# A change to a kernel

A Trainium2 kernel in Tile for eight cores. Each change is traced through the code before it is run; then its result is given, and at the end why.

## The inputs

From the reference program:

~~~python
D_MODEL = 1024
BATCH = 1
SEQ = 512
DEPTH = 1
LRU_WIDTH = D_MODEL
LRU_BLOCKS = 8
LRU_BLOCK_W = LRU_WIDTH // LRU_BLOCKS
LRU_CONV = 4
LRU_C = 8.0
HG_EXPAND = 128
HG_HEADS = D_MODEL // HG_EXPAND
HG_KDIM = HG_HEADS * HG_EXPAND
HG_VHEAD = D_MODEL // HG_HEADS
HG_VDIM = HG_HEADS * HG_VHEAD
HG_CHUNK = 32
D_FF = 2816
FFN_CONV = 3
EPS = 1e-6
IN_SPLITS = (LRU_WIDTH, LRU_WIDTH, HG_KDIM, HG_KDIM, HG_VDIM, HG_VDIM, D_MODEL, D_MODEL)
D_IN = LRU_WIDTH * 2 + HG_KDIM * 2 + HG_VDIM * 2 + D_MODEL * 2
kernel_name = "hybrid_rglru_hgrn2_convffn"
_drawn_inputs = setup_float32
def setup_float32(seed: int = 0) -> dict:
    key = jax.random.key(0)
    ks = jax.random.split(key, 24)
    f32 = jnp.float32
    def nrm(k, shape, fan_in):
        return jax.random.normal(k, shape, f32) * (fan_in ** -0.5)
    def gain(k, shape):
        return 1.0 + 0.02 * jax.random.normal(k, shape, f32)
    def bias(k, shape):
        return 0.02 * jax.random.normal(k, shape, f32)
    u = jax.random.uniform(ks[9], (DEPTH, LRU_WIDTH), f32, 0.9, 0.999)
    s = u ** (1.0 / LRU_C)
    lru_lambda = jnp.log(s) - jnp.log1p(-s)
    return {
        "x": jax.random.normal(ks[0], (BATCH, SEQ, D_MODEL), f32),
        "norm_pre_mix": gain(ks[1], (DEPTH, D_MODEL)),
        "w_in": nrm(ks[2], (DEPTH, D_MODEL, D_IN), D_MODEL),
        "conv_a_w": nrm(ks[3], (DEPTH, LRU_CONV, LRU_WIDTH), LRU_CONV),
        "conv_a_b": bias(ks[4], (DEPTH, LRU_WIDTH)),
        "lru_wa": nrm(ks[5], (DEPTH, LRU_BLOCKS, LRU_BLOCK_W, LRU_BLOCK_W), LRU_BLOCK_W),
        "lru_ba": bias(ks[6], (DEPTH, LRU_WIDTH)),
        "lru_wx": nrm(ks[7], (DEPTH, LRU_BLOCKS, LRU_BLOCK_W, LRU_BLOCK_W), LRU_BLOCK_W),
        "lru_bx": bias(ks[8], (DEPTH, LRU_WIDTH)),
        "lru_lambda": lru_lambda,
        "hg_lb_logits": 0.1 * jax.random.normal(ks[10], (DEPTH + 1, HG_KDIM), f32),
        "hg_norm_g": gain(ks[11], (DEPTH, HG_VDIM)),
        "w_branch_a": nrm(ks[12], (DEPTH, LRU_WIDTH, D_MODEL), LRU_WIDTH),
        "w_branch_b": nrm(ks[13], (DEPTH, HG_VDIM, D_MODEL), HG_VDIM),
        "w_out": nrm(ks[14], (DEPTH, D_MODEL, D_MODEL), D_MODEL),
        "norm_post_mix": gain(ks[15], (DEPTH, D_MODEL)),
        "norm_pre_ffn": gain(ks[16], (DEPTH, D_MODEL)),
        "w_up": nrm(ks[17], (DEPTH, D_MODEL, 2 * D_FF), D_MODEL),
        "conv_f_w": nrm(ks[18], (DEPTH, FFN_CONV, 2 * D_FF), FFN_CONV),
        "conv_f_b": bias(ks[19], (DEPTH, 2 * D_FF)),
        "w_down": nrm(ks[20], (DEPTH, D_FF, D_MODEL), D_FF),
        "norm_post_ffn": gain(ks[21], (DEPTH, D_MODEL)),
    }
def setup_float32(seed=0):
    import zlib
    import numpy as np
    out = dict(_drawn_inputs(seed))
    spreads = {}
    factors = {'lru_ba': 64.0,
     'lru_bx': 44.114,
     'hg_norm_g': 4.029,
     'norm_post_mix': 3.454,
     'norm_pre_ffn': 3.422,
     'conv_f_b': 3.471,
     'norm_post_ffn': 16.291}
    for name, (base, spread) in spreads.items():
        noise = np.random.default_rng([zlib.crc32(name.encode()), seed]).standard_normal(out[name].shape)
        drawn = base * np.exp(spread * noise) if base else spread * noise
        out[name] = __import__('jax').numpy.asarray(drawn.astype(out[name].dtype))
    for name, factor in factors.items():
        out[name] = (out[name] * factor).astype(out[name].dtype)
    return out
def setup_inputs():
    return {k: jnp.asarray(v).astype(jnp.bfloat16) for k, v in setup_float32(0).items()}
~~~

## The kernel

This version passes the check below.

~~~python
import math
from concourse import mybir
import concourse.bass as bass
BF = mybir.dt.bfloat16
F32 = mybir.dt.float32
A = mybir.ActivationFunctionType
ALU = mybir.AluOpType
ET = mybir.EngineType
EPS = 1e-6
G8 = [list(range(8))]
FF = 2816
FC = FF // 8
AXES = ("core_a", "core_b", "hbm")
def input_shard_spec():
    return {
        "conv_a_w": (None, None, AXES),
        "conv_a_b": (None, AXES),
        "lru_wa": (None, AXES, None, None),
        "lru_ba": (None, AXES),
        "lru_wx": (None, AXES, None, None),
        "lru_bx": (None, AXES),
        "lru_lambda": (None, AXES),
        "hg_lb_logits": (None, AXES),
        "hg_norm_g": (None, AXES),
        "w_branch_a": (None, None, AXES),
    }
def kernel(tc, ins, outs):
    nc = tc.nc
    out = outs[0]
    with tc.sbuf_pool(name="sb", bufs=1) as sb, tc.psum_pool(name="psA", bufs=3) as pA, tc.psum_pool(
        name="psB", bufs=5
    ) as pB, tc.sbuf_pool(name="rg", bufs=15) as rg, tc.sbuf_pool(name="rb", bufs=12) as rb_:
        pid = nc.sync.partition_id()
        with tc.manual_schedule(engines={ET.PE, ET.Activation, ET.DVE, ET.Pool, ET.SP}):
            _body(nc, tc, ins, out, sb, rg, rb_, pA, pB, pid)
def _body(nc, tc, ins, out, sb, rg, rb_, pA, pB, pid):
    act, dve, pool, pe, sp = nc.scalar, nc.vector, nc.gpsimd, nc.tensor, nc.sync
    def S(name, shape, dt=F32, tag=None):
        if tag is None and dt == F32 and math.prod(shape[1:]) == 512:
            return rg.tile(shape, dt, name=name, tag="ring")
        if tag is None and dt == BF and math.prod(shape[1:]) == 512 and name not in ("ones", "att_sb", "kT0", "kT1"):
            return rb_.tile(shape, dt, name=name, tag="ringb")
        if tag is None:
            return sb.tile(shape, dt, name=name)
        return sb.tile(shape, dt, name=name, tag=tag)
    def PA(name, shape, dt=F32):
        return pA.tile(shape, dt, name=name, tag="A")
    def PB(name, shape, dt=F32):
        return pB.tile(shape, dt, name=name, tag="B")
    x = ins["x"][0]
    xt = S("xt", [128, 4, 1024], BF, tag="xt")
    pr = S("pr", [11, 128], BF)
    dve.memset(pr[:], 0.0)
    prgx = S("prgx", [8, 128], BF)
    act.dma_start(out=prgx[:], in_=ins["norm_pre_mix"][0].rearrange("(k p) -> k p", p=128))
    act.dma_start(out=pr[0:4, :], in_=ins["conv_a_w"][0])
    act.dma_start(out=pr[4:5, :], in_=ins["conv_a_b"][:, :])
    act.dma_start(out=pr[5:6, :], in_=ins["lru_ba"][:, :])
    act.preload_act_table_set("natural_log_exp_and_others")
    xv = x.rearrange("(i p) c -> p i c", p=128)
    for h in range(2):
        sp.dma_start(out=xt[:, :, h * 512 : h * 512 + 512], in_=xv[:, :, h * 512 : h * 512 + 512])
    w_in = ins["w_in"][0]
    wga = S("wga", [128, 8, 8, 128], BF, tag="wgt")
    wg = {g: wga[:, g] for g in range(8)}
    chain = []
    def dep(d, on, why):
        tc.add_manual_dep(
            d.ins, on.ins.name,
            mybir.DependencyInfo(mybir.DependencyClass.Sync, mybir.DependencyReason.DATA), reason=why,
        )
    def paced(dma, depth, gate=None):
        chain.append(dma)
        if depth and len(chain) > depth:
            dep(dma, chain[-1 - depth], "pace")
        if gate is not None:
            dep(dma, gate, "gate")
        return dma
    def load_w(g, h0=0, h1=8):
        paced(sp.dma_start(
            out=wg[g][:, h0:h1],
            in_=w_in[h0 * 128 : h1 * 128, bass.ds(pid * 128 + g * 1024, 128)].rearrange("(k p) c -> p k c", p=128),
        ), 0)
    load_w(0, 0, 4)
    load_w(0, 4, 8)
    load_w(3)
    lwa = S("lwa", [128, 128], BF)
    lwx = S("lwx", [128, 128], BF)
    load_w(2)
    sp.dma_start(out=lwa[:], in_=ins["lru_wa"][0, 0])
    sp.dma_start(out=lwx[:], in_=ins["lru_wx"][0, 0])
    for g in (4, 1, 5, 7, 6):
        load_w(g)
    w_a = S("w_a", [128, 8, 128], BF)
    sp.dma_start(out=w_a[:], in_=ins["w_branch_a"][0].rearrange("(k p) c -> p k c", p=128))
    xm = S("xm", [64, 1024], BF)
    sp.dma_start(out=xm[:], in_=x[bass.ds(pid * 64, 64), :])
    w_b = S("w_b", [128, 8, 1024], BF, tag="wb")
    w_o = S("w_o", [128, 8, 1024], BF)
    for h in range(8):
        paced(sp.dma_start(out=w_b[:, h], in_=ins["w_branch_b"][0, h * 128 : h * 128 + 128]), 5)
    w_ov = ins["w_out"][0].rearrange("(k p) c -> p k c", p=128)
    for h in range(2):
        paced(sp.dma_start(out=w_o[:, h * 4 : h * 4 + 4, 0:512], in_=w_ov[:, h * 4 : h * 4 + 4, 0:512]), 5)
    w_up = S("w_up", [128, 8, 2, FC], BF, tag="wgt")
    prc = S("prc", [24, 128], BF)
    dve.memset(prc[:], 0.0)
    def load_prc():
        for v in range(2):
            o = pid * FC + v * FF
            for j in range(2):
                sp.dma_start(
                    out=prc[v * 6 + j * 3 : 3 + v * 6 + j * 3, :], in_=ins["conv_f_w"][0, :, bass.ds(o + j * 128, 128)]
                )
            sp.dma_start(out=prc[12 + v * 3 : 15 + v * 3, 0:96], in_=ins["conv_f_w"][0, :, bass.ds(o + 256, 96)])
            sp.dma_start(
                out=prc[18 + v * 3 : 20 + v * 3, :],
                in_=ins["conv_f_b"][0, bass.ds(o, 256)].rearrange("(j p) -> j p", p=128),
            )
            sp.dma_start(out=prc[20 + v * 3 : 21 + v * 3, 0:96], in_=ins["conv_f_b"][:, bass.ds(o + 256, 96)])
    load_prc()
    def load_late(gate):
        for h in range(4):
            paced(
                sp.dma_start(out=w_o[:, h * 2 : h * 2 + 2, 512:1024], in_=w_ov[:, h * 2 : h * 2 + 2, 512:1024]), 4,
                gate if h == 0 else None,
            )
    def load_up(v, gate=None):
        for h in range(2):
            paced(sp.dma_start(
                out=w_up[:, h * 4 : h * 4 + 4, v],
                in_=ins["w_up"][0, h * 512 : h * 512 + 512, bass.ds(pid * FC + v * FF, FC)].rearrange(
                    "(k p) c -> p k c", p=128
                ),
            ), 4, gate)
            gate = None
    w_d = [S(f"w_d{j}", [128, 8, 1024], BF, tag="wb" if j == 0 else None) for j in range(3)]
    wdv = ins["w_down"][0].rearrange("(r q) c -> q r c", q=FC)
    FT = [(0, 128), (128, 128), (256, 96)]
    def load_wd(js, gate=None, h0=0, h1=4):
        for j in js:
            o, n = FT[j]
            for h in range(h0, h1):
                paced(
                    sp.dma_start(out=w_d[j][0:n, h * 2 : h * 2 + 2], in_=wdv[o : o + n, h * 2 : h * 2 + 2, :]), 3, gate
                )
                gate = None
    ident = S("ident", [128, 128], BF)
    pool.memset(ident[:], 1.0)
    pool.affine_select(
        out=ident[:], in_=ident[:], pattern=[[1, 128]], compare_op=ALU.is_equal, fill=0.0, base=0, channel_multiplier=-1
    )
    for dst, n in (
        (pr[6:7, :], ins["lru_bx"][:, :]), (pr[7:8, :], ins["lru_lambda"][:, :]), (pr[8:10, :], ins["hg_lb_logits"][:, :]),
        (pr[10:11, :], ins["hg_norm_g"][:, :]),
    ):
        pool.dma_start(out=dst, in_=n)
    pr2 = S("pr2", [24, 128], BF)
    for i, n in enumerate(("norm_post_mix", "norm_pre_ffn", "norm_post_ffn")):
        pool.dma_start(out=pr2[i * 8 : i * 8 + 8, :], in_=ins[n][0].rearrange("(k p) -> k p", p=128))
    idf = S("idf", [128, 128])
    ones = S("ones", [128, 512], BF)
    dve.memset(ones[:], 1.0)
    cst = S("cst", [128, 4])
    dve.memset(cst[:, 0:1], EPS)
    dve.memset(cst[:, 1:2], 1e-18)
    dve.memset(cst[:, 2:3], math.log(0.5))
    eps_b, tiny_b, lnh_b = cst[:, 0:1], cst[:, 1:2], cst[:, 2:3]
    dve.tensor_copy(idf[:], ident[:])
    att_sb = S("att_sb", [128, 512], BF)
    mask = S("mask", [128, 128], BF)
    pool.memset(mask[:], 1.0)
    pool.affine_select(
        out=mask[:], in_=mask[:], pattern=[[1, 128]], compare_op=ALU.is_ge, fill=0.0, base=0, channel_multiplier=-1
    )
    pool.memset(mask[0:64, 64:128], 0.0)
    pool.memset(att_sb[:], 0.0)
    kT = [S(f"kT{e}", [128, 4, 128], BF) for e in range(2)]
    for e in range(2):
        pool.memset(kT[e][(1 - e) * 64 : (2 - e) * 64], 0.0)
    xaz = S("xaz", [128, 515], BF)
    pool.memset(xaz[:, 0:3], 0.0)
    yaR = [S(f"yaR{h}", [128, 8, 256], BF) for h in range(2)]
    zaR = S("zaR", [128, 8, 64], BF, tag="zaR")
    sbR = S("sbR", [128, 8, 64], BF, tag="sbR")
    ybR = S("ybR", [128, 8, 64], BF, tag="ybR")
    h2R = [S(f"h2R{h}", [128, 8, 256], BF) for h in range(2)]
    yRs = [S(f"yR{j}", [128, 8, 64], BF, tag=f"yR{j}") for j in range(3)]
    finR = S("finR", [64, 8, 1024], BF)
    warm = PA("warm", [128, 512])
    for i in range(6):
        pe.matmul(warm[:], lhsT=ones[:, 0:128], rhs=ones[:], start=True, stop=True)
    outs_ = [yaR[0][:], yaR[1][:], zaR[:], sbR[:], ybR[:], h2R[0][:], h2R[1][:], yRs[0][:], yRs[1][:], yRs[2][0:96], finR[:]]
    col = tc.collective(replica_groups=G8, shared_outs=outs_, sems=11)
    cc = col.__enter__()
    cs = cc.sems
    a2a_pat = dict(rearrange="R p S t -> S p R t")
    ag_pat = dict(repeat="R p f -> S p R f")
    def send_a2a(dst, src, sem):
        cc.remote_dma_broadcast_einops(dst, src, remote_sem=cs[sem], **a2a_pat)
        cc.wait_inc(cs[sem], 16, acquire=[dst])
    def send_ag(dst, src, sem):
        cc.remote_dma_broadcast_einops(dst, src, remote_sem=cs[sem], **ag_pat)
        cc.wait_inc(cs[sem], 16, acquire=[dst])
    ss = S("ss", [128, 2, 4])
    sr = S("sr", [128, 4])
    junk = S("junk", [128, 512], BF)
    junk2 = S("junk2", [128, 512], BF)
    rst = S("rst", [128, 4])
    xT = S("xT", [128, 8, 512], BF, tag="xT")
    xTp = [PB(f"xTp{c}", [128, 2, 512], BF) for c in range(4)]
    prm = S("prm", [128, 11])
    gx = S("prg", [128, 8])
    prgp = PA("prgp", [128, 8], BF)
    prp = PA("prp", [128, 11], BF)
    pe.transpose(prgp[:], prgx[:], ident[0:8, 0:8])
    dve.tensor_copy(gx[:], prgp[:])
    def square(h, i, eng):
        sl = xt[:, i, h * 512 : h * 512 + 512]
        if eng is act:
            act.activation(junk[:], sl, A.Square, accum_out=ss[:, h, i : i + 1])
        else:
            dve.scalar_tensor_tensor(
                out=junk2[:], in0=sl, scalar=1.0, in1=sl, op0=ALU.mult, op1=ALU.mult, accum_out=ss[:, h, i : i + 1]
            )
    sp_ = S("sp_", [128, 12])
    for h in range(2):
        for k in range(h * 4, h * 4 + 4):
            for i in range(4):
                pe.transpose(
                    xTp[k // 2][:, k % 2, i * 128 : (i + 1) * 128], xt[:, i, k * 128 : (k + 1) * 128], ident[:]
                )
        if h == 1:
            pe.transpose(prp[:], pr[:], ident[0:11, 0:11])
        for k in range(h * 4, h * 4 + 4):
            if k == 6:
                dve.tensor_copy(prm[:], prp[:])
            dve.tensor_scalar(
                out=xT[:, k], in0=xTp[k // 2][:, k % 2], scalar1=gx[:, k : k + 1], scalar2=None, op0=ALU.mult
            )
        for i in range(4):
            square(h, i, act if (h, i) != (1, 3) else dve)
    dve.tensor_tensor(out=sr[:], in0=ss[:, 0], in1=ss[:, 1], op=ALU.add)
    act.activation(sr[:], sr[:], A.Ln, scale=1.0 / 1024, bias=eps_b)
    act.activation(rst[:], sr[:], A.Exp, scale=-0.5)
    xas = S("xas", [128, 512])
    def proj(name, w, mids=(), src=None):
        p = PA(name, [128, 512])
        mids = dict(mids)
        for k in range(8):
            pe.matmul(p[:], lhsT=w[:, k], rhs=(xT if src is None else src)[:, k], start=k == 0, stop=k == 7)
            if k in mids:
                mids[k]()
        return p
    xa = proj("xa", wg[0])
    act.activation(xas[:], xa[:], A.Copy)
    act.activation(sp_[:, 0:1], prm[:, 7:8], A.Abs)
    act.activation(sp_[:, 1:2], sp_[:, 0:1], A.Exp, scale=-1.0)
    act.activation(sp_[:, 2:3], sp_[:, 1:2], A.Ln, bias=1.0)
    act.preload_act_table_set("exp_and_others")
    cd = S("cd", [128, 4, 128], BF, tag="cd")
    for j in range(4):
        pool.tensor_scalar(out=cd[:, j], in0=ident[:], scalar1=prm[:, j : j + 1], scalar2=1.0, op0=ALU.mult, op1=ALU.mult)
    dve.tensor_scalar(out=sp_[:, 3:4], in0=prm[:, 7:8], scalar1=-1.0, scalar2=0.0, op0=ALU.mult, op1=ALU.max)
    dve.tensor_tensor(out=sp_[:, 6:7], in0=prm[:, 8:9], in1=prm[:, 9:10], op=ALU.subtract)
    dve.tensor_scalar(out=sp_[:, 10:12], in0=prm[:, 5:7], scalar1=0.5, scalar2=None, op0=ALU.mult)
    hgn = S("hgn", [128, 1])
    dve.tensor_scalar(out=hgn[:], in0=prm[:, 10:11], scalar1=0.5, scalar2=None, op0=ALU.mult)
    dve.tensor_tensor(out=sp_[:, 3:4], in0=sp_[:, 3:4], in1=sp_[:, 2:3], op=ALU.add)
    dve.tensor_scalar(out=sp_[:, 4:5], in0=sp_[:, 3:4], scalar1=-4.0, scalar2=None, op0=ALU.mult)
    dve.tensor_scalar(out=sp_[:, 5:6], in0=sp_[:, 3:4], scalar1=4.0, scalar2=None, op0=ALU.mult)
    sc2, nsc2 = sp_[:, 4:5], sp_[:, 5:6]
    act.activation(sp_[:, 6:7], sp_[:, 6:7], A.Tanh, scale=0.5)
    rbp = PB("rbp", [128, 4, 128])
    def rbp_mm():
        for i in range(4):
            pe.matmul(
                rbp[:, i], lhsT=rst[:, i : i + 1].to_broadcast([128, 128]), rhs=idf[:], start=True, stop=True,
                skip_group_check=True,
            )
    fz = proj("fz", wg[3], {4: rbp_mm})
    rbx = S("rbx", [128, 512], tag="rbx")
    rbpf = rbp[:].rearrange("p a b -> p (a b)")
    dve.tensor_tensor(out=xaz[:, 3:515], in0=xas[:], in1=rbpf, op=ALU.mult)
    dve.tensor_copy(rbx[:], rbpf)
    fzz = S("fzz", [128, 512])
    dve.tensor_tensor(out=fzz[:], in0=fz[:], in1=rbx[:], op=ALU.mult)
    rbb = S("rbb", [128, 512], BF, tag="rbb")
    act.activation(rbb[:], rbx[:], A.Copy)
    thf = S("thf", [128, 512])
    act.activation(thf[:], fzz[:], A.Tanh, scale=0.5)
    dve.tensor_scalar(out=sp_[:, 7:8], in0=sp_[:, 6:7], scalar1=-0.25, scalar2=0.25, op0=ALU.mult, op1=ALU.add)
    dve.tensor_scalar(out=sp_[:, 8:9], in0=sp_[:, 7:8], scalar1=-1.0, scalar2=None, op0=ALU.mult)
    dve.tensor_scalar(out=sp_[:, 9:10], in0=sp_[:, 7:8], scalar1=-1.0, scalar2=1.0, op0=ALU.mult, op1=ALU.add)
    Bc, nBc, Ac = sp_[:, 7:8], sp_[:, 8:9], sp_[:, 9:10]
    xcp = PB("xcp", [128, 512])
    for j in range(4):
        pe.matmul(xcp[:], lhsT=cd[:, j], rhs=xaz[:, j : j + 512], start=j == 0, stop=j == 3)
    rp = PB("rp", [128, 512])
    ip = PB("ip", [128, 512])
    xcb = S("xcb", [128, 512], BF)
    xTn = S("xTn", [128, 8, 512], BF, tag="xt")
    def xn(eng, k):
        eng.tensor_tensor(out=xTn[:, k], in0=xT[:, k], in1=rbb[:], op=ALU.mult)
    xn(dve, 0)
    dve.tensor_scalar(out=xcb[:], in0=xcp[:], scalar1=prm[:, 4:5], scalar2=None, op0=ALU.add)
    def ri_mm():
        pe.matmul(rp[:], lhsT=lwa[:], rhs=xcb[:], start=True, stop=True)
        pe.matmul(ip[:], lhsT=lwx[:], rhs=xcb[:], start=True, stop=True)
    q = proj("q", wg[2], {4: ri_mm})
    thr = S("thr", [128, 512])
    act.activation(thr[:], rp[:], A.Tanh, scale=0.5, bias=sp_[:, 10:11])
    a = S("a", [128, 512])
    act.activation(a[:], thr[:], A.Exp, scale=sc2, bias=sc2)
    thi = S("thi", [128, 512])
    act.activation(thi[:], ip[:], A.Tanh, scale=0.5, bias=sp_[:, 11:12])
    T = S("T", [128, 512])
    act.activation(T[:], thr[:], A.Tanh, scale=nsc2, bias=nsc2)
    act.preload_act_table_set("natural_log_exp_and_others")
    f = S("f", [128, 512])
    dve.tensor_scalar(out=f[:], in0=thf[:], scalar1=Bc, scalar2=Ac, op0=ALU.mult, op1=ALU.add)
    for k in range(1, 4):
        xn(dve, k)
    kk = S("kk", [128, 512])
    a2 = S("a2", [128, 512])
    xn(pool, 4)
    pool.tensor_scalar(out=kk[:], in0=thf[:], scalar1=nBc, scalar2=Bc, op0=ALU.mult, op1=ALU.add)
    xn(pool, 5)
    pool.tensor_tensor(out=a2[:], in0=a[:], in1=a[:], op=ALU.mult)
    xn(pool, 6)
    xn(pool, 7)
    qz = S("qz", [128, 512])
    dve.tensor_tensor(out=qz[:], in0=q[:], in1=rbx[:], op=ALU.mult)
    uu = S("uu", [128, 512])
    dve.scalar_tensor_tensor(out=uu[:], in0=thi[:], scalar=1.0, in1=xcb[:], op0=ALU.add, op1=ALU.mult)
    dve.scalar_tensor_tensor(out=a2[:], in0=a2[:], scalar=1.0, in1=T[:], op0=ALU.add, op1=ALU.mult)
    lf = S("lf", [128, 512])
    act.activation(lf[:], f[:], A.Ln)
    act.activation(a2[:], a2[:], A.Ln, bias=tiny_b)
    act.activation(a2[:], a2[:], A.Exp, scale=0.5, bias=lnh_b)
    pool.tensor_tensor(out=uu[:], in0=uu[:], in1=a2[:], op=ALU.mult)
    v = PA("v", [128, 4, 128])
    for i in range(4):
        for k in range(8):
            pe.matmul(
                v[:, i], lhsT=xT[:, k, i * 128 : (i + 1) * 128], rhs=wg[4][:, k],
                start=(i == 0 and k == 0), stop=(i == 3 and k == 7), skip_group_check=True,
            )
    vt = S("vt", [128, 4, 128], BF)
    dve.tensor_tensor(out=vt[:], in0=v[:], in1=rst[:].unsqueeze(2).to_broadcast([128, 4, 128]), op=ALU.mult)
    Gc = S("Gc", [128, 8, 64])
    Gf = Gc[:].rearrange("p a b -> p (a b)")
    dve.tensor_tensor_scan(out=Gf, data0=ones[:], data1=lf[:], initial=0.0, op0=ALU.mult, op1=ALU.add)
    gd = S("gd", [128, 8, 64])
    dve.tensor_tensor(
        out=gd[:], in0=Gc[:], in1=Gc[:, :, 31:32].to_broadcast([128, 8, 64]), op=ALU.subtract
    )
    Ad = S("Ad", [128, 7])
    An = S("An", [128, 8])
    dve.memset(An[:, 7:8], 0.0)
    dve.tensor_tensor(out=Ad[:], in0=Gc[:, 1:8, 31], in1=Gc[:, 0:7, 31], op=ALU.subtract)
    Fi = S("Fi", [128, 512])
    Fq = S("Fq", [128, 512])
    gdf = gd[:].rearrange("p a b -> p (a b)")
    act.activation(Fi[:], gdf, A.Exp, scale=-1.0)
    act.activation(Fq[:], gdf, A.Exp)
    act.activation(An[:, 0:7], Ad[:], A.Exp)
    AnE = S("AnE", [128, 64, 8], tag="AnE")
    pool.tensor_copy(AnE[:], An[:].unsqueeze(1).to_broadcast([128, 64, 8]))
    ga = proj("ga", wg[1], src=xTn)
    og = proj("og", wg[5], src=xTn)
    ktb = S("ktb", [128, 512], BF)
    dve.tensor_tensor(out=ktb[:], in0=kk[:], in1=Fi[:], op=ALU.mult)
    qtb = S("qtb", [128, 512], BF)
    dve.tensor_tensor(out=qtb[:], in0=qz[:], in1=Fq[:], op=ALU.mult)
    kTp = PB("kTp", [128, 4, 128], BF)
    att = PB("att", [128, 4, 128])
    dS = [PB(f"dS{h}", [128, 64, 8]) for h in range(2)]
    def kT_mm():
        for i in range(4):
            pe.transpose(kTp[:, i], ktb[:, i * 128 : (i + 1) * 128], ident[:])
        dve.tensor_copy(kT[0][0:64], kTp[0:64])
        dve.tensor_copy(kT[1][64:128], kTp[64:128])
    def att_mm():
        for i in range(4):
            c = slice(i * 128, (i + 1) * 128)
            pe.matmul(att[:, i], lhsT=ktb[:, c], rhs=qtb[:, c], start=True, stop=True, skip_group_check=True)
    def dS_mm():
        for h in range(2):
            for n in range(8):
                i, e = n // 2, n % 2
                pe.matmul(
                    dS[h][:, :, n], lhsT=kT[e][:, i], rhs=vt[:, i, h * 64 : h * 64 + 64], start=True, stop=True,
                    skip_group_check=True,
                )
    gB = proj("gB", wg[7], {0: kT_mm, 2: att_mm, 5: dS_mm}, src=xTn)
    attv = att_sb[:].rearrange("p (a b) -> p a b", a=4)
    act.activation(attv, att[:], A.Copy)
    pool.affine_select(
        out=attv, in_=attv, pattern=[[0, 4], [1, 128]], compare_op=ALU.is_ge, fill=0.0, base=0, channel_multiplier=-1
    )
    pool.memset(attv[0:64, :, 64:128], 0.0)
    act.preload_act_table_set("gelu_apprx_tanh_and_others")
    gel = S("gel", [128, 512], BF)
    act.activation(gel[:], ga[:], A.Gelu_apprx_tanh)
    tho = S("tho", [128, 512])
    act.activation(tho[:], og[:], A.Tanh, scale=0.5)
    act.preload_act_table_set("natural_log_exp_and_others")
    hh = S("hh", [128, 512], BF)
    dve.tensor_tensor_scan(out=hh[:], data0=a[:], data1=uu[:], initial=0.0, op0=ALU.mult, op1=ALU.add)
    gA = proj("gA", wg[6], src=xTn)
    U = S("U", [128, 128, 8], BF)
    ya = [S(f"ya{h}", [128, 256], BF) for h in range(2)]
    for h in range(2):
        dve.tensor_tensor_scan(
            out=U[:, h * 64 : h * 64 + 64].rearrange("p e n -> p (e n)"),
            data0=dS[h][:].rearrange("p e n -> p (e n)"),
            data1=AnE[:].rearrange("p e n -> p (e n)"),
            initial=0.0, op0=ALU.add, op1=ALU.mult,
        )
        if h == 0:
            for j in range(2):
                c = slice(j * 256, j * 256 + 256)
                dve.tensor_tensor(out=ya[j][:], in0=hh[:, c], in1=gel[:, c], op=ALU.mult)
                send_ag(yaR[j][:], ya[j][:], 0 if j == 0 else 10)
    dve.scalar_tensor_tensor(out=tho[:], in0=tho[:], scalar=1.0, in1=og[:], op0=ALU.add, op1=ALU.mult)
    oT = PB("oT", [128, 512])
    for i in range(4):
        pe.matmul(
            oT[:, i * 128 : (i + 1) * 128], lhsT=vt[:, i], rhs=att_sb[:, i * 128 : (i + 1) * 128],
            start=i == 0, stop=False, skip_group_check=True,
        )
    for n in range(1, 8):
        pe.matmul(
            oT[:, n * 64 : (n + 1) * 64], lhsT=U[:, :, n - 1], rhs=qtb[:, n * 64 : (n + 1) * 64],
            start=False, stop=n == 7, skip_group_check=True,
        )
    sq = S("sq", [128, 512], BF)
    act.activation(sq[:], oT[:], A.Square)
    yn = S("yn", [128, 512])
    dve.scalar_tensor_tensor(out=yn[:], in0=oT[:], scalar=hgn[:], in1=tho[:], op0=ALU.mult, op1=ALU.mult)
    ssb = PB("ssb", [128, 512])
    pe.matmul(ssb[:], lhsT=ones[:, 0:128], rhs=sq[:], start=True, stop=True)
    rb = S("rb", [128, 512])
    act.activation(rb[:], ssb[:], A.Ln, scale=1.0 / 128, bias=eps_b)
    act.activation(rb[:], rb[:], A.Exp, scale=-0.5)
    yb = S("yb", [128, 512], BF)
    gate = dve.tensor_tensor(out=yb[:], in0=yn[:], in1=rb[:], op=ALU.mult)
    act.preload_act_table_set("exp_and_others")
    thB = S("thB", [128, 512], BF)
    act.activation(thB[:], gB[:], A.Tanh, scale=0.5)
    thA = S("thA", [128, 512])
    act.activation(thA[:], gA[:], A.Tanh, scale=0.5)
    act.preload_act_table_set("natural_log_exp_and_others")
    send_a2a(ybR[:], yb[:].rearrange("p (s t) -> p s t", s=8), 3)
    send_a2a(sbR[:], thB[:].rearrange("p (s t) -> p s t", s=8), 1)
    load_late(gate)
    xmp = PB("xmp", [128, 8, 64], BF)
    for k in range(8):
        pe.transpose(xmp[:, k], xm[:, k * 128 : (k + 1) * 128], ident[0:64, 0:64])
    pr2p = PB("pr2p", [128, 24], BF)
    pe.transpose(pr2p[:], pr2[:], ident[0:24, 0:24])
    prcp = PB("prcp", [128, 24], BF)
    pe.transpose(prcp[:], prc[:], ident[0:24, 0:24])
    pmc = S("pmc", [128, 24])
    dve.tensor_copy(pmc[:], prcp[:])
    xmT = S("xmT", [128, 8, 64], tag="xmT")
    act.activation(xmT[:], xmp[:], A.Copy)
    pm2 = S("pm2", [128, 24])
    dve.tensor_copy(pm2[:], pr2p[:])
    g1b = pm2[:, 0:8].unsqueeze(2).to_broadcast([128, 8, 64])
    g2b = pm2[:, 8:16].unsqueeze(2).to_broadcast([128, 8, 64])
    zap = PA("zap", [128, 512])
    for h in range(2):
        for k in range(8):
            pe.matmul(
                zap[:, h * 256 : h * 256 + 256], lhsT=w_a[:, k], rhs=yaR[h][:, k], start=(h == 0 and k == 0),
                stop=(h == 1 and k == 7), skip_group_check=True,
            )
    xmb = S("xmb", [128, 8, 64], BF)
    act.activation(xmb[:], xmp[:], A.Copy)
    zaG = S("zaG", [128, 512], BF)
    gate = dve.scalar_tensor_tensor(out=zaG[:], in0=thA[:], scalar=1.0, in1=zap[:], op0=ALU.add, op1=ALU.mult)
    send_a2a(zaR[:], zaG[:].rearrange("p (s t) -> p s t", s=8), 2)
    load_up(0, gate)
    load_up(1)
    load_wd([1], h1=2)
    def mm64(name, w, rhs):
        ps = [PB(name + "ab"[c], [128, 4, 64]) for c in range(2)]
        for c in range(2):
            for k in range(8):
                for m in range(4):
                    mm = c * 4 + m
                    pe.matmul(
                        ps[c][:, m], lhsT=w[:, k, mm * 128 : (mm + 1) * 128], rhs=rhs[:, k],
                        start=(k == 0 and m == 0), stop=(k == 7 and m == 3), skip_group_check=True,
                    )
        return ps
    zb = mm64("zb", w_b, ybR)
    mx2 = S("mx2", [128, 8, 64])
    mxb = S("mxb", [128, 8, 64], BF)
    hs = [slice(0, 4), slice(4, 8)]
    for c in hs:
        dve.scalar_tensor_tensor(
            out=mx2[:, c], in0=sbR[:, c], scalar=1.0, in1=zb[c.start // 4][:], op0=ALU.add, op1=ALU.mult
        )
        dve.tensor_tensor(out=mxb[:, c], in0=mx2[:, c], in1=zaR[:, c], op=ALU.add)
    o2 = mm64("o2", w_o, mxb)
    osq = S("osq", [128, 8, 64], BF)
    og1 = S("og1", [128, 8, 64], BF)
    for c in hs:
        act.activation(osq[:, c], o2[c.start // 4][:], A.Square)
        dve.tensor_tensor(out=og1[:, c], in0=o2[c.start // 4][:], in1=g1b[:, c], op=ALU.mult)
    def colsum(name, src):
        p = PB(name, [128, 64])
        for m in range(8):
            pe.matmul(p[:], lhsT=ones[:, 0:128], rhs=src[:, m], start=m == 0, stop=m == 7)
        return p
    p0 = colsum("p0", osq)
    r1 = S("r1", [128, 64])
    r1b = S("r1b", [128, 64], BF)
    act.activation(r1[:], p0[:], A.Ln, scale=0.25 / 1024, bias=eps_b)
    act.activation(r1b[:], r1[:], A.Exp, scale=-0.5, bias=lnh_b)
    act.activation(r1[:], r1[:], A.Exp, scale=-0.5, bias=lnh_b)
    xb = S("xb", [128, 8, 64], BF)
    xsq = S("xsq", [128, 8, 64], BF)
    for c in hs:
        dve.tensor_tensor(out=xb[:, c], in0=og1[:, c], in1=r1b[:].unsqueeze(1).to_broadcast([128, 4, 64]), op=ALU.mult)
    for c in hs:
        dve.tensor_tensor(out=xb[:, c], in0=xb[:, c], in1=xmb[:, c], op=ALU.add)
        if c.start == 0:
            act.activation(xsq[:, c], xb[:, c], A.Square)
        else:
            dve.tensor_tensor(out=xsq[:, c], in0=xb[:, c], in1=xb[:, c], op=ALU.mult)
    p1 = colsum("p1", xsq)
    fill = PA("fill", [128, 512])
    for i in range(8):
        pe.matmul(fill[:], lhsT=ones[:, 0:128], rhs=ones[:], start=True, stop=True)
    r2 = S("r2", [128, 64])
    r2b = S("r2b", [128, 64], BF)
    act.activation(r2[:], p1[:], A.Ln, scale=1.0 / 1024, bias=eps_b)
    act.activation(r2b[:], r2[:], A.Exp, scale=-0.5)
    xg = S("xg", [128, 8, 64], BF)
    for c in hs:
        dve.tensor_tensor(out=xg[:, c], in0=xb[:, c], in1=g2b[:, c], op=ALU.mult)
    act.preload_act_table_set("gelu_apprx_tanh_and_others")
    for h in range(2):
        h2 = S(f"h2{h}", [128, 4, 64], BF)
        gate = dve.tensor_tensor(
            out=h2[:], in0=xg[:, h * 4 : h * 4 + 4], in1=r2b[:].unsqueeze(1).to_broadcast([128, 4, 64]), op=ALU.mult
        )
        send_ag(h2R[h][:], h2[:].rearrange("p k t -> p (k t)"), 4 + h)
    load_wd([0], gate)
    load_wd([1], h0=2)
    load_wd([2])
    x1 = S("x1", [128, 8, 64], tag="x1")
    pool.tensor_tensor(out=x1[:], in0=og1[:], in1=r1[:].unsqueeze(1).to_broadcast([128, 8, 64]), op=ALU.mult)
    pool.tensor_tensor(out=x1[:], in0=x1[:], in1=xmT[:], op=ALU.add)
    hv = [h2R[h][:].rearrange("p r (k t) -> p r k t", k=4) for h in range(2)]
    cv = {}
    def up_mm(p, v_, j, h):
        o, n = FT[j]
        for k in range(4):
            pe.matmul(
                p[0:n], lhsT=w_up[:, h * 4 + k, v_, o : o + n], rhs=hv[h][:, :, k, :],
                start=h == 0 and k == 0, stop=h == 1 and k == 3,
            )
    def conv3(p, v_, j):
        n = FT[j][1]
        c = S(f"c{j}{v_}", [128, 512])
        wb = v_ * 6 + j * 3 if j < 2 else 12 + v_ * 3
        bb = 18 + v_ * 3 + j
        act.activation(c[0:n], p[0:n], A.Identity, scale=pmc[0:n, wb + 2 : wb + 3], bias=pmc[0:n, bb : bb + 1])
        for t in (1, 0):
            s = 2 - t
            dve.scalar_tensor_tensor(
                out=c[0:n, s:], in0=p[0:n, : 512 - s], scalar=pmc[0:n, wb + t : wb + t + 1], in1=c[0:n, s:],
                op0=ALU.mult, op1=ALU.add,
            )
        cv[v_, j] = c
    def gelu(j):
        c, n = cv[0, j], FT[j][1]
        act.activation(c[0:n], c[0:n], A.Gelu_apprx_tanh)
    for j, (o, n) in enumerate(FT):
        ps = [(PA if (j, v_) in ((0, 0), (0, 1), (1, 0)) else PB)(f"up{j}{v_}", [128, 512]) for v_ in range(2)]
        for v_, h in [(v_, h) for h in range(2) for v_ in range(2)] if j == 0 else [(v_, h) for v_ in range(2) for h in range(2)]:
            up_mm(ps[v_], v_, j, h)
        conv3(ps[0], 0, j)
        conv3(ps[1], 1, j)
        gelu(j)
        y = S(f"y{j}", [128, 8, 64], BF)
        yf = y[:].rearrange("p a b -> p (a b)")
        dve.tensor_tensor(out=yf[0:n], in0=cv[0, j][0:n], in1=cv[1, j][0:n], op=ALU.mult)
        send_a2a(yRs[j][0:n], y[0:n], 6 + j)
    act.preload_act_table_set("natural_log_exp_and_others")
    o3 = PB("o3", [128, 8, 64])
    for j, (o, n) in enumerate(FT):
        for r in range(8):
            for m in range(8):
                pe.matmul(
                    o3[:, m], lhsT=w_d[j][0:n, r, m * 128 : (m + 1) * 128], rhs=yRs[j][0:n, r],
                    start=(j == 0 and r == 0 and m == 0), stop=(j == 2 and r == 7 and m == 7), skip_group_check=True,
                )
    def rms64(name, src):
        sq_ = S(name + "sq", [128, 8, 64], BF)
        act.activation(sq_[:], src[:], A.Square)
        p = PB(name + "p", [128, 64])
        for m in range(8):
            pe.matmul(p[:], lhsT=ones[:, 0:128], rhs=sq_[:, m], start=m == 0, stop=m == 7)
        r = S(name + "r", [128, 64])
        act.activation(r[:], p[:], A.Ln, scale=1.0 / 1024, bias=eps_b)
        act.activation(r[:], r[:], A.Exp, scale=-0.5)
        return r
    r3 = rms64("r3", o3)
    og3 = S("og3", [128, 8, 64])
    dve.tensor_tensor(
        out=og3[:], in0=o3[:], in1=pm2[:, 16:24].unsqueeze(2).to_broadcast([128, 8, 64]), op=ALU.mult
    )
    dve.tensor_tensor(out=og3[:], in0=og3[:], in1=r3[:].unsqueeze(1).to_broadcast([128, 8, 64]), op=ALU.mult)
    x2 = S("x2", [128, 8, 64], BF)
    dve.tensor_tensor(out=x2[:], in0=og3[:], in1=x1[:], op=ALU.add)
    fp = PB("fp", [64, 1024], BF)
    for k in range(8):
        pe.transpose(fp[:, k * 128 : (k + 1) * 128], x2[:, k], ident[:])
    fin = S("fin", [64, 1024], BF)
    dve.tensor_copy(fin[:], fp[:])
    cc.remote_dma_broadcast_einops(finR[:], fin[:], remote_sem=cs[9], **ag_pat)
    cc.wait_inc(cs[9], 16, acquire=[finR[:]])
    col.__exit__(None, None, None)
    sp.dma_start(out=out[0].rearrange("(r p) c -> p r c", p=64), in_=finR[:])
~~~

## The check

Each version is built for the chip and then run in the instruction-level simulator with its race detector on. The run must end, and the outputs must be finite and agree with the reference within bounds. A version can fail by a data race, a semaphore race, a deadlock, NaN or inf, wrong values, a read of memory that it has not written, or a refusal by the build. The simulator fills memory that was never written with NaN and refuses most reads of bytes that still belong to an earlier tile. Tile gives a tile its slot at its first write; tiles of one tag take their slots in the order in which the code first writes them, while other ready work may be reordered; a deadlock over slots is found when the kernel is built.

## Change 1, to the kernel above

~~~diff
--- before.py
+++ after.py
@@ -119,11 +119,11 @@
             )
             sp.dma_start(out=prc[20 + v * 3 : 21 + v * 3, 0:96], in_=ins["conv_f_b"][:, bass.ds(o + 256, 96)])
     load_prc()
-    def load_late(gate):
-        for h in range(4):
+    def load_late(gate, h0, h1):
+        for h in range(h0, h1):
             paced(
                 sp.dma_start(out=w_o[:, h * 2 : h * 2 + 2, 512:1024], in_=w_ov[:, h * 2 : h * 2 + 2, 512:1024]), 4,
-                gate if h == 0 else None,
+                gate if h == h0 else None,
             )
     def load_up(v, gate=None):
         for h in range(2):
@@ -175,9 +175,7 @@
     )
     pool.memset(mask[0:64, 64:128], 0.0)
     pool.memset(att_sb[:], 0.0)
-    kT = [S(f"kT{e}", [128, 4, 128], BF) for e in range(2)]
-    for e in range(2):
-        pool.memset(kT[e][(1 - e) * 64 : (2 - e) * 64], 0.0)
+    kT = S("kT0", [128, 4, 128], BF)
     xaz = S("xaz", [128, 515], BF)
     pool.memset(xaz[:, 0:3], 0.0)
     yaR = [S(f"yaR{h}", [128, 8, 256], BF) for h in range(2)]
@@ -288,7 +286,6 @@
     rbb = S("rbb", [128, 512], BF, tag="rbb")
     act.activation(rbb[:], rbx[:], A.Copy)
     thf = S("thf", [128, 512])
-    act.activation(thf[:], fzz[:], A.Tanh, scale=0.5)
     dve.tensor_scalar(out=sp_[:, 7:8], in0=sp_[:, 6:7], scalar1=-0.25, scalar2=0.25, op0=ALU.mult, op1=ALU.add)
     dve.tensor_scalar(out=sp_[:, 8:9], in0=sp_[:, 7:8], scalar1=-1.0, scalar2=None, op0=ALU.mult)
     dve.tensor_scalar(out=sp_[:, 9:10], in0=sp_[:, 7:8], scalar1=-1.0, scalar2=1.0, op0=ALU.mult, op1=ALU.add)
@@ -303,7 +300,8 @@
     def xn(eng, k):
         eng.tensor_tensor(out=xTn[:, k], in0=xT[:, k], in1=rbb[:], op=ALU.mult)
     xn(dve, 0)
-    dve.tensor_scalar(out=xcb[:], in0=xcp[:], scalar1=prm[:, 4:5], scalar2=None, op0=ALU.add)
+    act.activation(xcb[:], xcp[:], A.Identity, bias=prm[:, 4:5])
+    act.activation(thf[:], fzz[:], A.Tanh, scale=0.5)
     def ri_mm():
         pe.matmul(rp[:], lhsT=lwa[:], rhs=xcb[:], start=True, stop=True)
         pe.matmul(ip[:], lhsT=lwx[:], rhs=xcb[:], start=True, stop=True)
@@ -319,15 +317,14 @@
     act.preload_act_table_set("natural_log_exp_and_others")
     f = S("f", [128, 512])
     dve.tensor_scalar(out=f[:], in0=thf[:], scalar1=Bc, scalar2=Ac, op0=ALU.mult, op1=ALU.add)
-    for k in range(1, 4):
+    for k in range(1, 5):
         xn(dve, k)
     kk = S("kk", [128, 512])
     a2 = S("a2", [128, 512])
-    xn(pool, 4)
+    xn(pool, 5)
     pool.tensor_scalar(out=kk[:], in0=thf[:], scalar1=nBc, scalar2=Bc, op0=ALU.mult, op1=ALU.add)
-    xn(pool, 5)
+    xn(pool, 6)
     pool.tensor_tensor(out=a2[:], in0=a[:], in1=a[:], op=ALU.mult)
-    xn(pool, 6)
     xn(pool, 7)
     qz = S("qz", [128, 512])
     dve.tensor_tensor(out=qz[:], in0=q[:], in1=rbx[:], op=ALU.mult)
@@ -335,7 +332,9 @@
     dve.scalar_tensor_tensor(out=uu[:], in0=thi[:], scalar=1.0, in1=xcb[:], op0=ALU.add, op1=ALU.mult)
     dve.scalar_tensor_tensor(out=a2[:], in0=a2[:], scalar=1.0, in1=T[:], op0=ALU.add, op1=ALU.mult)
     lf = S("lf", [128, 512])
-    act.activation(lf[:], f[:], A.Ln)
+    th = [slice(0, 256), slice(256, 512)]
+    for c in th:
+        act.activation(lf[:, c], f[:, c], A.Ln)
     act.activation(a2[:], a2[:], A.Ln, bias=tiny_b)
     act.activation(a2[:], a2[:], A.Exp, scale=0.5, bias=lnh_b)
     pool.tensor_tensor(out=uu[:], in0=uu[:], in1=a2[:], op=ALU.mult)
@@ -350,11 +349,17 @@
     dve.tensor_tensor(out=vt[:], in0=v[:], in1=rst[:].unsqueeze(2).to_broadcast([128, 4, 128]), op=ALU.mult)
     Gc = S("Gc", [128, 8, 64])
     Gf = Gc[:].rearrange("p a b -> p (a b)")
-    dve.tensor_tensor_scan(out=Gf, data0=ones[:], data1=lf[:], initial=0.0, op0=ALU.mult, op1=ALU.add)
+    for c in th:
+        dve.tensor_tensor_scan(
+            out=Gf[:, c], data0=ones[:, c], data1=lf[:, c], initial=0.0 if c.start == 0 else Gf[:, 255:256],
+            op0=ALU.mult, op1=ALU.add,
+        )
     gd = S("gd", [128, 8, 64])
-    dve.tensor_tensor(
-        out=gd[:], in0=Gc[:], in1=Gc[:, :, 31:32].to_broadcast([128, 8, 64]), op=ALU.subtract
-    )
+    for h in range(2):
+        n = slice(h * 4, h * 4 + 4)
+        dve.tensor_tensor(
+            out=gd[:, n], in0=Gc[:, n], in1=Gc[:, n, 31:32].to_broadcast([128, 4, 64]), op=ALU.subtract
+        )
     Ad = S("Ad", [128, 7])
     An = S("An", [128, 8])
     dve.memset(An[:, 7:8], 0.0)
@@ -362,15 +367,18 @@
     Fi = S("Fi", [128, 512])
     Fq = S("Fq", [128, 512])
     gdf = gd[:].rearrange("p a b -> p (a b)")
-    act.activation(Fi[:], gdf, A.Exp, scale=-1.0)
+    for c in th:
+        act.activation(Fi[:, c], gdf[:, c], A.Exp, scale=-1.0)
     act.activation(Fq[:], gdf, A.Exp)
     act.activation(An[:, 0:7], Ad[:], A.Exp)
+    act.preload_act_table_set("gelu_apprx_tanh_and_others")
     AnE = S("AnE", [128, 64, 8], tag="AnE")
     pool.tensor_copy(AnE[:], An[:].unsqueeze(1).to_broadcast([128, 64, 8]))
     ga = proj("ga", wg[1], src=xTn)
     og = proj("og", wg[5], src=xTn)
     ktb = S("ktb", [128, 512], BF)
-    dve.tensor_tensor(out=ktb[:], in0=kk[:], in1=Fi[:], op=ALU.mult)
+    for c in th:
+        dve.tensor_tensor(out=ktb[:, c], in0=kk[:, c], in1=Fi[:, c], op=ALU.mult)
     qtb = S("qtb", [128, 512], BF)
     dve.tensor_tensor(out=qtb[:], in0=qz[:], in1=Fq[:], op=ALU.mult)
     kTp = PB("kTp", [128, 4, 128], BF)
@@ -379,8 +387,7 @@
     def kT_mm():
         for i in range(4):
             pe.transpose(kTp[:, i], ktb[:, i * 128 : (i + 1) * 128], ident[:])
-        dve.tensor_copy(kT[0][0:64], kTp[0:64])
-        dve.tensor_copy(kT[1][64:128], kTp[64:128])
+        dve.tensor_copy(kT[:], kTp[:])
     def att_mm():
         for i in range(4):
             c = slice(i * 128, (i + 1) * 128)
@@ -390,17 +397,17 @@
             for n in range(8):
                 i, e = n // 2, n % 2
                 pe.matmul(
-                    dS[h][:, :, n], lhsT=kT[e][:, i], rhs=vt[:, i, h * 64 : h * 64 + 64], start=True, stop=True,
+                    dS[h][:, :, n], lhsT=kT[e * 64 : e * 64 + 64, i], rhs=vt[e * 64 : e * 64 + 64, i, h * 64 : h * 64 + 64],
+                    start=True, stop=True,
                     skip_group_check=True,
                 )
-    gB = proj("gB", wg[7], {0: kT_mm, 2: att_mm, 5: dS_mm}, src=xTn)
+    gB = proj("gB", wg[7], {0: kT_mm, 2: att_mm, 4: dS_mm}, src=xTn)
     attv = att_sb[:].rearrange("p (a b) -> p a b", a=4)
     act.activation(attv, att[:], A.Copy)
     pool.affine_select(
         out=attv, in_=attv, pattern=[[0, 4], [1, 128]], compare_op=ALU.is_ge, fill=0.0, base=0, channel_multiplier=-1
     )
     pool.memset(attv[0:64, :, 64:128], 0.0)
-    act.preload_act_table_set("gelu_apprx_tanh_and_others")
     gel = S("gel", [128, 512], BF)
     act.activation(gel[:], ga[:], A.Gelu_apprx_tanh)
     tho = S("tho", [128, 512])
@@ -408,7 +415,6 @@
     act.preload_act_table_set("natural_log_exp_and_others")
     hh = S("hh", [128, 512], BF)
     dve.tensor_tensor_scan(out=hh[:], data0=a[:], data1=uu[:], initial=0.0, op0=ALU.mult, op1=ALU.add)
-    gA = proj("gA", wg[6], src=xTn)
     U = S("U", [128, 128, 8], BF)
     ya = [S(f"ya{h}", [128, 256], BF) for h in range(2)]
     for h in range(2):
@@ -421,26 +427,30 @@
         if h == 0:
             for j in range(2):
                 c = slice(j * 256, j * 256 + 256)
-                dve.tensor_tensor(out=ya[j][:], in0=hh[:, c], in1=gel[:, c], op=ALU.mult)
+                gate = dve.tensor_tensor(out=ya[j][:], in0=hh[:, c], in1=gel[:, c], op=ALU.mult)
                 send_ag(yaR[j][:], ya[j][:], 0 if j == 0 else 10)
+    load_late(gate, 0, 2)
     dve.scalar_tensor_tensor(out=tho[:], in0=tho[:], scalar=1.0, in1=og[:], op0=ALU.add, op1=ALU.mult)
     oT = PB("oT", [128, 512])
-    for i in range(4):
-        pe.matmul(
-            oT[:, i * 128 : (i + 1) * 128], lhsT=vt[:, i], rhs=att_sb[:, i * 128 : (i + 1) * 128],
-            start=i == 0, stop=False, skip_group_check=True,
-        )
-    for n in range(1, 8):
-        pe.matmul(
-            oT[:, n * 64 : (n + 1) * 64], lhsT=U[:, :, n - 1], rhs=qtb[:, n * 64 : (n + 1) * 64],
-            start=False, stop=n == 7, skip_group_check=True,
-        )
     sq = S("sq", [128, 512], BF)
-    act.activation(sq[:], oT[:], A.Square)
     yn = S("yn", [128, 512])
-    dve.scalar_tensor_tensor(out=yn[:], in0=oT[:], scalar=hgn[:], in1=tho[:], op0=ALU.mult, op1=ALU.mult)
     ssb = PB("ssb", [128, 512])
-    pe.matmul(ssb[:], lhsT=ones[:, 0:128], rhs=sq[:], start=True, stop=True)
+    def oT_mm():
+        for i in range(4):
+            pe.matmul(
+                oT[:, i * 128 : (i + 1) * 128], lhsT=vt[:, i], rhs=att_sb[:, i * 128 : (i + 1) * 128],
+                start=i == 0, stop=False, skip_group_check=True,
+            )
+        for n in range(1, 8):
+            pe.matmul(
+                oT[:, n * 64 : (n + 1) * 64], lhsT=U[:, :, n - 1], rhs=qtb[:, n * 64 : (n + 1) * 64],
+                start=False, stop=n == 7, skip_group_check=True,
+            )
+        act.activation(sq[:], oT[:], A.Square)
+        dve.scalar_tensor_tensor(out=yn[:], in0=oT[:], scalar=hgn[:], in1=tho[:], op0=ALU.mult, op1=ALU.mult)
+    def ssb_mm():
+        pe.matmul(ssb[:], lhsT=ones[:, 0:128], rhs=sq[:], start=True, stop=True)
+    gA = proj("gA", wg[6], {3: oT_mm, 6: ssb_mm}, src=xTn)
     rb = S("rb", [128, 512])
     act.activation(rb[:], ssb[:], A.Ln, scale=1.0 / 128, bias=eps_b)
     act.activation(rb[:], rb[:], A.Exp, scale=-0.5)
@@ -454,7 +464,15 @@
     act.preload_act_table_set("natural_log_exp_and_others")
     send_a2a(ybR[:], yb[:].rearrange("p (s t) -> p s t", s=8), 3)
     send_a2a(sbR[:], thB[:].rearrange("p (s t) -> p s t", s=8), 1)
-    load_late(gate)
+    load_late(gate, 2, 4)
+    zap = PA("zap", [128, 512])
+    def zap_mm(h):
+        for k in range(8):
+            pe.matmul(
+                zap[:, h * 256 : h * 256 + 256], lhsT=w_a[:, k], rhs=yaR[h][:, k], start=(h == 0 and k == 0),
+                stop=(h == 1 and k == 7), skip_group_check=True,
+            )
+    zap_mm(0)
     xmp = PB("xmp", [128, 8, 64], BF)
     for k in range(8):
         pe.transpose(xmp[:, k], xm[:, k * 128 : (k + 1) * 128], ident[0:64, 0:64])
@@ -464,19 +482,16 @@
     pe.transpose(prcp[:], prc[:], ident[0:24, 0:24])
     pmc = S("pmc", [128, 24])
     dve.tensor_copy(pmc[:], prcp[:])
+    fill0 = PA("fill0", [128, 512])
+    for i in range(2):
+        pe.matmul(fill0[:], lhsT=ones[:, 0:128], rhs=ones[:], start=True, stop=True)
+    zap_mm(1)
     xmT = S("xmT", [128, 8, 64], tag="xmT")
     act.activation(xmT[:], xmp[:], A.Copy)
     pm2 = S("pm2", [128, 24])
     dve.tensor_copy(pm2[:], pr2p[:])
     g1b = pm2[:, 0:8].unsqueeze(2).to_broadcast([128, 8, 64])
     g2b = pm2[:, 8:16].unsqueeze(2).to_broadcast([128, 8, 64])
-    zap = PA("zap", [128, 512])
-    for h in range(2):
-        for k in range(8):
-            pe.matmul(
-                zap[:, h * 256 : h * 256 + 256], lhsT=w_a[:, k], rhs=yaR[h][:, k], start=(h == 0 and k == 0),
-                stop=(h == 1 and k == 7), skip_group_check=True,
-            )
     xmb = S("xmb", [128, 8, 64], BF)
     act.activation(xmb[:], xmp[:], A.Copy)
     zaG = S("zaG", [128, 512], BF)
~~~

### Trace

1. Hunks, in order.
 - `load_late(gate, h0, h1)`: the right half of `w_o`, in two calls.
 - `kT`: one tile named `kT0`, with no zero memsets.
 - `thf` Tanh moves after `xcb`; `xcb` moves from DVE to ACT (PSUM `xcp`, `prm[:, 4:5]`).
 - `xn`: DVE takes k=1..4, Pool takes 5..7.
 - `lf`, the `Gf` scan, `gd`, `Fi` and `ktb` are split into two halves.
 - The gelu table preload moves earlier.
 - `kT` gets one full copy; `dS` matmuls use 64-partition operands and run after k=4.
 - `gA` now encloses `oT_mm` (k=3) and `ssb_mm` (k=6).
 - `zap` is split around the transposes; `fill0` is added under tag A.

2. Late weights: the calls cover h=0,1 and then h=2,3. Each h writes rows `h*2 : h*2+2` of `w_o`, so all eight rows are written. The first gate is `ya[1]` and the second is `yb`, both real DVE instructions traced before the call. Could the early gate hold SP against something it feeds? `ya` needs `hh` and `gel`, neither of which depends on those `w_o` columns. No cycle.

3. `kT` tag: `"kT0"` is in the exclusion list of `S`, so it stays outside `ringb` and takes its own slot. Every byte is written by `dve.tensor_copy(kT[:], kTp[:])`, [128,4,128] from [128,4,128], so the removed memsets leave no unwritten part. `kTp` is one bf16 tile of 1 KiB per partition.

4. `xcb` on ACT: `act.activation(xcb[:], xcp[:], A.Identity, bias=prm[:, 4:5])` reads fp32 PSUM and writes bf16 SBUF, with a [128,1] pointer bias. `conv3` uses Identity under another set; the Trainium skill's ScalarE page lists copy and identity as filler in every set. ACT runs `rbb`, `xcb`, `thf`. `xcb` waits on `xcp`, whose inputs are `cd` and `xaz`; `xaz` comes from `xas`, written earlier on ACT. PE issues `xcp` before `q`. Closed. `f` and `kk` still follow `thf`.

5. `xn` coverage: DVE does 0, then `range(1, 5)` gives 1,2,3,4; Pool does 5,6,7. All eight slices of `xTn` are written before `ga` reads them.

6. Halves. First trip: `lf[:, 0:256]`, scan with initial 0.0. Second: columns 256:512, initial `Gf[:, 255:256]`, the last cumulative sum of the first half. That carry is a read after write on DVE, which Tile tracks. `gd` h=0 uses chunks 0..3 and h=1 uses 4..7, each with its own column 31. `Fi` and `ktb` cover 0:256 and 256:512. Values are unchanged.

7. Rings. For `ring` the first-write order remains xas, fzz, thf, thr, a, thi, T, f, kk, a2, qz, uu, lf, Gc, gd (15), then Fi, Fq, tho, yn, rb, thA. Fi reuses `xas`, last read by `xaz`. For `ringb`: junk, junk2, xcb, vt, ktb, qtb, gel, hh, sq, yb, thB, xmb (12), then zaG on `junk`. Moving `zap` does not put `zaG` before `xmb`.

8. PSUM A: warm, prgp, prp, xa, fz, q, v, ga, og, gB, gA, zap, fill0, fill, up00, up01, up10. `gA` reuses `ga` after `gel`, `zap` reuses `og` after the two `tho` instructions, and `fill0` reuses `gB` after `thB`. Can these waits close a loop with PE? `thB` follows `rb`, which needs `ssb`; `ssb_mm` sits at gA k=6, well before `fill0`. `thA` comes after gA k=7. No loop.

9. PSUM B: five slots go to xTp0..3 and rbp; then xcp, rp, ip, kTp, att; then dS0, dS1, oT, ssb, xmp. dS0 follows the read of xcp, dS1 that of rp, oT that of ip. These readers are earlier ACT work.

10. `gA` with nested work: at k=3 PE issues `oT`, needing `U`, `vt`, `att_sb` and `qtb`. `U` is written by the DVE scans traced earlier, from `dS`. `sq` runs on ACT and then `ssb` at k=6. `gA`, `oT` and `ssb` are different live tiles, thus different banks, so the interleaved accumulations keep their bits.

11. `zap`: only h=0,k=0 has start, so the second half's columns have clear bits and its first write overwrites. The transposes and `fill0` between are in other banks. Waiting earlier for `yaR` holds nothing that produces it, since the `ya` and `yb` sends are traced earlier.

12. Now `dS`: `lhsT=kT[e * 64 : e * 64 + 64, i], rhs=vt[e * 64 : e * 64 + 64, i, h * 64 : h * 64 + 64]`. Trip n=0: i=0, e=0, partitions 0..63, K=64, M=128, N=64. Trip n=1: e=1, partitions 64..127. Middle trip n=4: i=2, e=0. Last n=7: i=3, e=1. The shapes agree and the sum keeps only the previously nonzero rows, so values are right. Each operand starts at 0 or 64, a legal row position.

13. Where do these land? All eight go to `dS[h][:, :, n]`, stride 8 fp32, in one 2 KiB tile, i.e. one bank and all four quadrants. Before, each was a K=128 matmul at row position 0; now row positions alternate 0, 64, 0, 64 in that bank. Does queue order separate them? The Trainium skill's TensorE page says matmuls in distinct row groups run concurrently, about 4 ns between starts, though completing in order. Its PSUM page says different row tiles may not access one bank at the same time, that software must synchronise them, and that disjoint bytes do not save them.

14. Is there a line that orders n=0 and n=1? The loop has only consecutive `pe.matmul` calls, with no `dep` and no other engine's result between. Tile leaves two TensorE instructions to queue order and excepts row tiles from its safety, asking for one PSUM tile per row tile. Each `dS[h]` mixes both. The conflict stays open on every adjacent pair, h=0 and h=1 alike.

15. Weighing: slots, tables, bytes and accumulations close. The remaining fault is the unordered pair of row-tile writes into one bank at `dS_mm`, first met between n=0 and n=1. The uncertainty is whether the simulator's detector models row-tile overlap on PE; if it treats the engine as one ordered stream, the version would pass. The forecast is a PSUM bank conflict.

Verdict before the run: it fails with a data race (chance of passing: 42 in 100).

### Result

The version failed with a data race.

~~~text
concourse.bass_interp.WorkerRaceCondition: Worker process crashed during simulation: 1 (exit code 1), 2 (exit code 1), 3 (exit code 1), 4 (exit code 1), 5 (exit code 1), 6 (exit code 1), 7 (exit code 1), 8 (exit code 1)
Worker 1 raised bass_rust.PsumBankConflict: PSUM bank conflict (core 0): PE WRITE(dS0_478) and the earlier PE WRITE(dS0_478) both use PSUM bank 3, partitions 0-31, and nothing orders them: the earlier instruction is PE instruction #268 and engine PE is only synchronized with PE instructions through #250. PSUM collision: two Tensor Engine matmuls from different row tiles (stationary operands at SBUF partitions 0 and 64, tiling mode 64x128) write the same PSUM bank quadrant (partitions 0-127 and 0-127) without ordering. The PE array runs different row tiles of one tiling mode concurrently; on tr [cut]
Prior Instruction I-495 :  PE Matmult out=[dt.float32@dS0_478_set:[[512, 128], [8, 64]]] in=[dt.bfloat16@vt_432_set:[[512, 64], [1, 64]], dt.bfloat16@kT0_195_set:[[512, 64], [1, 128]]] start_tensor_calc=True stop_tensor_calc=True tile_size=(64, 128) tile_position=(0, 0) ldweights=False  layer=timed_kernel
Current Instruction I-496 :  PE Matmult out=[dt.float32@dS0_478_set+1:[[512, 128], [8, 64]]] in=[dt.bfloat16@vt_432_set+32768:[[512, 64], [1, 64]], dt.bfloat16@kT0_195_set+32768:[[512, 64], [1, 128]]] start_tensor_calc=True stop_tensor_calc=True tile_size=(64, 128) tile_position=(64, 0) ldweights=False  layer=timed_kernel
Prior Instruction Traceback:
File "kernel.py", line 35, in kernel
_body(nc, tc, ins, out, sb, rg, rb_, pA, pB, pid)
File "kernel.py", line 404, in _body
gB = proj("gB", wg[7], {0: kT_mm, 2: att_mm, 4: dS_mm}, src=xTn)
File "kernel.py", line 251, in proj
mids[k]()
File "kernel.py", 
~~~

## Trying a fix

Steps 12 to 15 found it: the message's PE instructions I-495 and I-496 are trips n=0 and n=1 of `dS_mm`, at tile positions (0, 0) and (64, 0), both writing `dS0_478` in bank 3 with PE synchronized only through #250. Both operands need one full-height row tile again, with zero rows selecting the half.

~~~diff
--- before.py
+++ after.py
@@ -176,5 +176,7 @@
     pool.memset(mask[0:64, 64:128], 0.0)
     pool.memset(att_sb[:], 0.0)
-    kT = S("kT0", [128, 4, 128], BF)
+    kT = [S(f"kT{e}", [128, 4, 128], BF) for e in range(2)]
+    for e in range(2):
+        pool.memset(kT[e][(1 - e) * 64 : (2 - e) * 64], 0.0)
     xaz = S("xaz", [128, 515], BF)
     pool.memset(xaz[:, 0:3], 0.0)
@@ -388,5 +390,6 @@
         for i in range(4):
             pe.transpose(kTp[:, i], ktb[:, i * 128 : (i + 1) * 128], ident[:])
-        dve.tensor_copy(kT[:], kTp[:])
+        dve.tensor_copy(kT[0][0:64], kTp[0:64])
+        dve.tensor_copy(kT[1][64:128], kTp[64:128])
     def att_mm():
         for i in range(4):
@@ -398,5 +401,5 @@
                 i, e = n // 2, n % 2
                 pe.matmul(
-                    dS[h][:, :, n], lhsT=kT[e * 64 : e * 64 + 64, i], rhs=vt[e * 64 : e * 64 + 64, i, h * 64 : h * 64 + 64],
+                    dS[h][:, :, n], lhsT=kT[e][:, i], rhs=vt[:, i, h * 64 : h * 64 + 64],
                     start=True, stop=True,
                     skip_group_check=True,
~~~

All sixteen `dS` matmuls now have K=128 at row position 0, so no two row tiles meet in a bank. Zeros in the other half of `kT[e]` leave each sum unchanged, and both halves of both tiles are written. `kT1` takes back 1 KiB per partition that the passing kernel already held. The remaining risk is a second fault in the moved `oT_mm`, `zap_mm` or `fill0` work, whose slot waits appear to close. Chance of passing: 90 in 100.

The patched version passed the check.

The run confirms that full-height `dS` matmuls clear the conflict and that no second fault fails the check; the patched version was not run on a chip. The patch cures the fault. It gives up the single `kT` tile, its one full copy, the dropped memsets and the 64-row matmuls, with any overlap of their row tiles. A PSUM tile per row tile would also separate the writes, but each scan reads both parities as one operand.

## Why change 1 failed

The rule is in the Trainium skill's PSUM page: different row tiles may not access one bank at the same time, and software must order them. In the original kernel the zero halves of `kT[e]` kept every `dS` matmul at one row position.

The fault is real on a chip too: that page measures error 1004 from four fp32 columns per matmul, and these have 64.

The trace in hindsight. Steps 13 and 14 decided it, and they hold: row positions alternate between 0 and 64 in one bank, with nothing between adjacent `pe.matmul` calls. The first run settles step 15's doubt: the detector does model row-tile overlap. The patched version's pass bears out the forecast that the moved `oT_mm`, `zap_mm` and `fill0` work closes no loop in the check.

To carry over. When a matmul's contraction is cut to part of the partitions, list the start partition of each stationary operand and check that no two different row tiles of one tiling mode write one PSUM bank quadrant without ordering. Zero rows in one full-height operand keep a single row position.
